# A change to a kernel

A Trainium2 kernel in raw Bass. Each change is traced through the code before it is run; then its result is given, and at the end why.

## The inputs

From the reference program:

~~~python
D_MODEL = 2048
BATCH = 1
SEQ = 256
DEPTH = 1
CHUNK = 64
D_MIX = D_MODEL
D_LRU = D_MIX // 2
D_POOL = D_MIX - D_LRU
LRU_HEADS = 16
LRU_HEAD_DIM = D_LRU // LRU_HEADS
CONV_WIDTH = 4
LRU_C = 8.0
POOL_WINDOWS = (2, 4, 8, 16)
POOL_GROUPS = len(POOL_WINDOWS)
POOL_GROUP_DIM = D_POOL // POOL_GROUPS
D_FF = ((8 * D_MODEL + 3 * 256 - 1) // (3 * 256)) * 256
N_MOD = 6
EPS = 1e-6
RET_HEADS = 4
RET_HEAD_DIM = 256
RET_WIDTH = RET_HEADS * RET_HEAD_DIM
RET_CHUNK = 128
RET_ROPE_THETA = 10000.0
MOBA_HEADS = 8
MOBA_HEAD_DIM = 128
MOBA_WIDTH = MOBA_HEADS * MOBA_HEAD_DIM
MOBA_BLOCK = 256
MOBA_TOPK = 3
MOBA_Q_CHUNK = 64
ROPE_THETA = 500000.0
ROT_DIM = MOBA_HEAD_DIM // 4
D_FF_2 = 5632
CONV_WIDTH_2 = 3
IN_SIZES = (RET_WIDTH, RET_WIDTH, RET_WIDTH, RET_WIDTH,
            MOBA_WIDTH, MOBA_WIDTH, MOBA_WIDTH,
            D_MODEL, D_MODEL)
IN_TOTAL = sum(IN_SIZES)
_drawn_inputs = setup_inputs
def setup_inputs(seed=0):
    out = dict(first_inputs(seed))
    for name, value in second_inputs(seed + 1).items():
        if name != "x":
            out[name + "_2"] = value
    return out
def setup_inputs(seed=0):
    import zlib
    import numpy as np
    out = dict(_drawn_inputs(seed))
    spreads = {}
    factors = {'g_norm_mix': 3.073,
     'b_conv': 3.804,
     'b_rg_a': 8.0,
     'b_rg_i': 8.0,
     'g_norm_ffn': 3.075,
     'ret_norm_w_2': 3.356,
     'conv_b_2': 8.0}
    for name, (base, spread) in spreads.items():
        noise = np.random.default_rng([zlib.crc32(name.encode()), seed]).standard_normal(out[name].shape)
        drawn = base * np.exp(spread * noise) if base else spread * noise
        out[name] = __import__('jax').numpy.asarray(drawn.astype(out[name].dtype))
    for name, factor in factors.items():
        out[name] = (out[name] * factor).astype(out[name].dtype)
    return out
~~~

## The kernel

This version passes the check below. Parts that the changes do not touch are left out, as marked.

~~~python
from contextlib import ExitStack
import concourse.bass as bass
import concourse.mybir as mybir
import numpy as np
F32 = mybir.dt.float32
F32R = mybir.dt.float32r
ACT = mybir.ActivationFunctionType
ALU = mybir.AluOpType
AX = mybir.AxisListType
P = 128
T = 256
D = 2048
DB = D // P
SLAB = 256
CHUNKS = 4
# ... lines 16 to 27 left out
N_MOD = 6
# ... lines 29 to 34 left out
IN_SLABS = (2 * D_LRU + D_LRU) // SLAB
OUT_SLABS = D // SLAB
IN2_SLABS = (4 * 1024 + 3 * 1024 + 2 * D) // SLAB
ADA_COLS = 1024
ADA_PARTS = N_MOD * D // ADA_COLS
ADA_FIRST = ADA_PARTS - 1
RIDE_PARTS = range(ADA_FIRST, ADA_PARTS)
ADA_ORDER = (2, 0, 3, 1, 4, 5, 8, 6, 9, 7, 10, 11)
PIECES = DB // 2
EARLY = 2
EARLY_RING = 4
LATE_SLOTS = (0, 1, 4, 5)
HALF_SLABS = 8
HALF_CHUNKS = 2 * HALF_SLABS
TENSOR_PARTS = 6
TENSOR_LAST = 6
TENSOR_PIECES = TENSOR_PARTS * PIECES + TENSOR_LAST
SUMS = [(n, k) for n in range(TENSOR_PARTS, ADA_PARTS) for k in range(2 * TENSOR_LAST if n == TENSOR_PARTS else 0, DB)]
# ... lines 53 to 59 left out
    at = [1, 1, 3, 3, 5, 5, 6, 6, 8, 8, 10, 10, 12, 12, 13, 13]
    at += [FOURS[r // 4] for r in range(TENSOR_PIECES - 4 * PIECES)]
    return at
RIDE_AT = _rides()
# ... lines 64 to 66 left out
LAST_RIDE = {n: RIDE_AT[min(PIECES * (n - EARLY + 1), len(RIDE_AT)) - 1] for n in range(EARLY, TENSOR_PARTS + 1)}
# ... lines 68 to 101 left out
def build(nc, dram, out):
    ctx = ExitStack()
    def at(name, shape, offset, dt=F32):
        return nc.alloc_sbuf_tensor_at(name, shape, dt, offset=offset)
    top = 16512
    def place(size):
        nonlocal top
        where, top = top, top + size
        return where
    raw = at("raw", [P, RAW, KT, SLAB], place(RAW * KT * SLAB * 4))
    split = at("split", [P, RING, KT, 2, SLAB], place(RING * KT * 2 * SLAB * 4), F32R)
    H_AT = place(DB * 2 * T * 4)
    h_s = at("h_s", [P, DB, 2, T], H_AT, F32R)
    MID = place(DB * 2 * T * 4)
    x_t = at("x_t", [P, DB, T], place(DB * T * 4))
    low = at("low", [P, 2, 2, T], place(2 * 2 * T * 4))
    val_at = place(2 * 2 * T * 4)
    val = at("val", [P, 2, 2, T], val_at)
    val4 = at("val4", [P, 4, T], val_at)
    par = at("par", [P, N_PARAMS], place(N_PARAMS * 4))
    mod = at("mod", [P, N_MOD * DB], place(N_MOD * DB * 4))
    ident = at("ident", [P, P], place(P * 4))
# ... lines 124 to 130 stand in the diff
    lam_p = at("lam_p", [P, LB], place(32))
    lam_8 = at("lam_8", [P, LB], place(32))
    lam_n8 = at("lam_n8", [P, LB], place(32))
    inv_n = at("inv_n", [P, 16], place(64))
    s_max = at("s_max", [P, 2], place(32))
    s_neg = at("s_neg", [P, 2], place(32))
    s_sum = at("s_sum", [P, 2], place(32))
    s_inv = at("s_inv", [P, 2], place(32))
    SSQ = place(2048)
    ssq = at("ssq", [P, 2, T], SSQ)
    RSTD = place(1024)
    rstd = at("rstd", [P, T], RSTD)
    diag = at("diag", [P, 2, P], RSTD)
    F = place(0)
# ... lines 145 to 153 left out
    g_r = at("g_r", [P, LB, T], MID + 24576)
    sig_m = at("sig_m", [P, DB, T], MID + 16384)
    WPAD = 16
# ... lines 157 to 163 stand in the diff
    part_f = at("part_f", [P, FFN_GROUPS[0], 2, 2, T], MID)
    down_0 = at("down_0", [P, DB, T], F + 24576)
    w_pool = at("w_pool_sb", [P, 4, 2, 256], MID + 8192)
    PAD = CONV - 1
    xr_pad = at("xr_pad", [P, LB, PAD + T], F + 28672)
    lru_t = at("lru_t", [P, LB, T], F + 28672)
    xc = at("xc", [P, LB, T], F + 36960)
    pool_a = at("pool_a", [P, 2, WPAD + T], F + 45152 + 2176)
    pool_b = at("pool_b", [P, 2, WPAD + T], SSQ)
    qk_m = at("qk_m", [P, MOBA_HEADS, 2, T], F)
    o_m = at("o_m", [P, MOBA_HEADS, 2, T], F, F32R)
    v_m = at("v_m", [P, 2, 1024], F + 16384)
    sig_r = at("sig_r", [P, DB, T], F + 16384)
    rope_r = at("rope_r", [P, 2, T], F + 32768)
    rope_m = at("rope_m", [ROT, 2, T], F + 34816)
    decay = at("decay", [P, RET_HEADS, T], F + 36864)
    cmask = at("cmask", [P, 3 * P], F + 40960)
    prob = at("prob", [P, 2, 3 * P], F + 42496)
    prob_t = at("prob_t", [P, 3 * P], F + 45568)
    turned_m = at("turned_m", [ROT, 2, T], F + 42496)
    PAD_2 = CONV_2 - 1
    sq_gf = at("sq_gf", [P, 2, 2, T], F + 16384)
    ssq_gf = at("ssq_gf", [P, 2, T], F + 20480)
    rstd_h = at("rstd_h", [P, T], F + 47360)
    rstd_col = at("rstd_col", [P, 2], F + 48384)
# ... lines 189 to 192 left out
    def col(name, k=0, n=1):
        a = PARAMS[name][0] + k
        return par[:, a:a + n]
    ps = ctx.enter_context(nc.psum_tensor("ps", [P, 2, 2, 512], F32))
    pm = [ctx.enter_context(nc.psum_tensor(f"pm{k}", [P, 512], F32)) for k in range(4)]
# ... lines 198 to 215 left out
    def ada_sums(n):
        return acc_ada[:, n % 2, :]
# ... lines 218 to 221 left out
    def sem(name):
        return ctx.enter_context(nc.semaphore(name))
# ... lines 224 to 238 left out
    rows_ready = sem("rows_ready")
    add_loaded = [sem(f"add_loaded{k}") for k in range(OUT_ADD_RING)]
    ada_added = sem("ada_added")
    diag_ready = sem("diag_ready")
    rstd_spread = sem("rstd_spread")
    half_done = sem("half_done")
# ... lines 245 to 251 stand in the diff
    x_updated = sem("x_updated")
    ssq_added = sem("ssq_added")
    gf_squared = sem("gf_squared")
# ... lines 255 to 313 left out
    S_IN = 0
    S_OUT = S_IN + IN_SLABS
# ... lines 316 to 334 left out
    block = ctx.enter_context(nc.Block())
    @block.sync
    def _(sp):
        sp.dma_start(par[:, :], dram["params"]).then_inc(params_loaded, 16)
        def load(pair, c, src, kt=KT):
            if not (isinstance(pair, int) and pair == 0):
                sp.wait_ge(lo_ready, 2 * CHUNKS * pair + c - RAW + 1)
            sp.dma_start(raw[:, c, 0:kt, :].rearrange("p k n -> p (k n)"), src).then_inc(raw_loaded[c], 16)
# ... lines 343 to 345 left out
        def load_ada(slot, n, i):
            part = ADA_ORDER[n]
            src = dram["w_ada"][2 * i * P:2 * i * P + 2 * P, part * ADA_COLS:(part + 1) * ADA_COLS]
            sp.dma_start(ada_slot(slot), src.rearrange("(k p) n -> p k n", p=P)).then_inc(ada_loaded[slot], 16)
        for piece in range(EARLY * PIECES):
            if piece >= EARLY_RING:
                sp.wait_ge(ada_multiplied, piece - EARLY_RING + 1)
# ... lines 353 to 355 left out
        for G in range(2, DOWN_0 + CHUNKS * OUT_SLABS):
            for r, at in enumerate(LOAD_AT):
                if at == G:
                    piece = EARLY * PIECES + r
                    slot, _, free = ada_place(piece)
                    if free > 0:
                        sp.wait_ge(ada_multiplied, free)
# ... lines 363 to 365 left out
            if G == X_AGAIN:
                sp.wait_ge(ada_multiplied, TENSOR_PIECES - 2)
                sp.dma_start(x_t[:, :, :], dram["x_fm"].rearrange("(b p) t -> p b t", p=P)).then_inc(x_loaded, 16)
            for j, at in enumerate(ADD_AT):
                if at == G - RAW:
                    where, slot, _ = add_slot(j)
                    if j == 0:
                        sp.wait_ge(chunk_used, CHUNKS * S_OUT)
                    elif j == OUT_ADDS:
                        sp.wait_ge(ada_multiplied, TENSOR_PIECES)
                    if OUT_ADD_RING <= j < OUT_ADDS:
                        sp.wait_ge(ada_added, j - OUT_ADD_RING + 1)
                    elif j >= OUT_ADDS + FFN_ADD_RING:
                        sp.wait_ge(ada_added, j - FFN_ADD_RING + 1)
                    part, k = ADA_ORDER[SUMS[j][0]], SUMS[j][1]
                    src = dram["w_ada"][k * P:(k + 1) * P, part * ADA_COLS:(part + 1) * ADA_COLS] if part < ADA_FIRST \
                        else dram["w_ada_late"][k * P:(k + 1) * P, part - ADA_FIRST]
                    sp.dma_start(where, src).then_inc(add_loaded[slot], 16)
# ... lines 384 to 388 left out
            if S < S_OUT:
                src = dram["w_in"][S, c]
            elif S < S_FFN:
                src = dram["w_out"][S - S_OUT, c]
            elif G < DOWN_0:
                half, r = divmod(G - PASS, PASS_CHUNKS)
                e, c = divmod(r, 2) if half or r >= CHUNKS else (r % 2, r // 2)
                src = (dram["w_ffn_gate"], dram["w_ffn_up"])[e % 2][e // 2, 2 * half + c]
            else:
                src = dram["w_ffn_down0"][(G - DOWN_0) // CHUNKS, (G - DOWN_0) % CHUNKS]
# ... lines 399 to 421 left out
        for j, (at, n) in enumerate(OUT_BLOCKS):
# ... lines 423 to 427 left out
    def _(pool):
        pool.memset(ones[:, :], 1.0).then_inc(constants, 1)
# ... lines 430 to 445 left out
        pool.wait_ge(evacuated, S_FFN + 2 * (2 * FFN_GROUPS[0] + OUT_SLABS) + HALF_SLABS + FFN_HALF)
# ... lines 447 to 459 left out
    def _(pe):
# ... lines 461 to 471 left out
        def multiply(G, slot, s, acts, k0, kt, first, last, tok=False, ready=None):
            pe.wait_ge(lo_ready, G + 1)
            for k in range(kt):
# ... lines 475 to 484 left out
                for b in range(2):
                    if tok:
                        mm = pe.matmul(ps[:, s, b, 0:SLAB], acts[:, k0 + k, 1, b * P:(b + 1) * P],
                                       split[:, slot, k, 0, :], start=False, stop=stop)
                    else:
                        mm = pe.matmul(ps[:, s, b, 0:T], split[:, slot, k, 1, b * P:(b + 1) * P],
                                       acts[:, k0 + k, 0, :], start=False, stop=stop)
            mm.then_inc(chunk_used, 1)
# ... lines 493 to 498 stand in the diff
            if i == 0 and n >= 2:
                pe.wait_ge(mod_ready, n - 1)
            pe.wait_ge(ada_loaded[slot], 16 * times)
# ... lines 502 to 536 stand in the diff
                pe.wait_ge(gf_added, OUT_SLABS)
                pe.matmul(pm[1][:, T:2 * T], ones[:, :], ssq_gf[:, 0, :], start=True, stop=False)
                pe.matmul(pm[1][:, T:2 * T], ones[:, :], ssq_gf[:, 1, :], start=False, stop=True)
            pe.matmul(pm[1][:, 0:T], ones[:, :], ssq[:, 0, :], start=True, stop=False)
            pe.matmul(pm[1][:, 0:T], ones[:, :], ssq[:, 1, :], start=False, stop=True).then_inc(ssq_summed, 1)
        def closing(S, s, acts, kt, n, turn):
            pe.wait_ge(evacuated, evac_count_of(S) - 1)
            for c in range(CHUNKS):
# ... lines 545 to 549 left out
                for k, b in order:
                    weights, x = split[:, c, k, :, b * P:(b + 1) * P], acts[:, c * kt + k, :, :]
                    first, last = c == 0 and k == 0, c == CHUNKS - 1 and k == kt - 1
                    pe.matmul(ps[:, s, b, 0:T], weights[:, 0, :], x[:, 0, :], start=first, stop=False)
                    pe.matmul(ps[:, s, b, 0:T], weights[:, 0, :], x[:, 1, :], start=False, stop=False)
                    mm = pe.matmul(ps[:, s, b, 0:T], weights[:, 1, :], x[:, 0, :], start=False, stop=last)
                    if last and b == 0:
                        mm.then_inc(half_done, 1)
                mm.then_inc(chunk_used, 1)
# ... lines 559 to 562 left out
            for k in range(2):
                for b, tokens in halves:
                    pe.matmul(pm[1][:, b:b + 1], ssq[:, k, tokens], ones[:, 0:1], start=(k == 0 and b == 0), stop=False)
            pe.wait_ge(half_squared, turn + 1)
            for b, tokens in halves:
                pe.matmul(pm[1][:, b:b + 1], val[:, s, 0, tokens], ones[:, 0:1], start=False, stop=False)
            pe.wait_ge(squared, OUT_SLABS * (n + 1))
            for b, tokens in halves:
                mm = pe.matmul(pm[1][:, b:b + 1], val[:, s, 1, tokens], ones[:, 0:1], start=False, stop=(b == 1))
            mm.then_inc(ssq_summed, 1)
            for b, tokens in halves:
                pe.wait_ge(diag_ready, 2 * turn + b + 1)
                pe.matmul(pm[1][:, T + b * P:T + (b + 1) * P], ones[:, :], diag[:, b, :], start=True, stop=True)\
                  .then_inc(rstd_spread, 1)
        def normed(k, n=None):
            def guard(c):
                if n is not None and c == 2:
                    sum_squares(n)
                pe.wait_ge(h_ready, DB * k + KT * (c + 1))
# ... lines 582 to 594 stand in the diff
                pe.wait_ge(side_loaded, 16 * 4)
            if q >= 1:
                pe.wait_ge(gates_read, q)
            for b in range(2):
                blk = 2 * q + b
                pe.matmul(pm[b][:, 0:T], rg_a[:, blk, :], xc[:, blk, :], start=True, stop=True)
                mm = pe.matmul(pm[b][:, T:2 * T], rg_i[:, blk, :], xc[:, blk, :], start=True, stop=True)
            mm.then_inc(gates_mm, 1)
        def pool_product(g):
# ... lines 604 to 609 left out
            for b in range(2):
                for k in range(2):
                    mm = pe.matmul(pm[0][:, b * T:(b + 1) * T], w_pool[:, g, k, b * P:(b + 1) * P],
                                   pool_x[:, g, k, WPAD:], start=(k == 0), stop=(k == 1))
            mm.then_inc(pool_mm, 1)
        def half_slab(E, after=None):
            if E >= 2:
                pe.wait_ge(evacuated, E - 1)
            for c in range(2):
                k0 = KT * (2 * (E // HALF_SLABS) + c)
# ... lines 620 to 640 left out
        def half_pairs():
            first_pair(S_FFN)
            for e in range(2, 2 * FFN_HALF):
                pe.wait_ge(evacuated, S_FFN + HALF_SLABS + e - 1)
# ... lines 645 to 694 left out
        def moba_turn(h):
# ... lines 696 to 699 left out
            for j in range(3):
                mm = pe.transpose(pm[2][:, j * P:(j + 1) * P], prob[:, h % 2, j * P:(j + 1) * P], ident[:, :])
            mm.then_inc(turned, 1)
# ... lines 703 to 710 left out
        def ret_score(h):
# ... lines 712 to 716 left out
            for k in range(2):
                mm = pe.matmul(pm[0][:, T:3 * P], qk_r[:, h, 1, k, P:T], qk_r[:, h, 0, k, P:T],
                               start=(k == 0), stop=(k == 1))
            mm.then_inc(ret_scores, 1)
        def ret_out(h):
# ... lines 722 to 725 left out
            for e in range(2):
                c0 = h * RET_DIM + e * P
                pe.matmul(pm[1][:, e * T:(e + 1) * T], v_r[:, 0, c0:c0 + P], prob[:, h % 2, 0:T], start=True, stop=False)
                mm = pe.matmul(pm[1][:, e * T + P:(e + 1) * T], v_r[:, 1, c0:c0 + P], prob[:, h % 2, T:3 * P],
                               start=False, stop=True)
            mm.then_inc(ret_mm, 1)
        def ret_sum(h):
# ... lines 733 to 736 left out
            pe.matmul(pm[2][:, 0:T], ones[:, :], val[:, 0, 1, :], start=False, stop=True).then_inc(ret_summed, 1)
        for q in range(IN2_SLABS):
# ... lines 739 to 742 left out
            if q == 2:
                pe.wait_ge(rstd_ready, 1)
                pe.wait_ge(ident_loaded, 16)
                for b in range(2):
                    mm = pe.matmul(pm[3][:, b:b + 1], rstd_h[:, b * P:(b + 1) * P], ident[:, 0:1], start=True, stop=True)
                mm.then_inc(rstd_turned, 1)
# ... lines 749 to 760 left out
        with pe.Fori(0, OUT_SLABS) as m:
            for s, acts in ((0, o_r), (1, o_m)):
                pe.wait_ge(evacuated, m * 2 + HALF_SLABS + FFN_HALF + S_MERGE + s - 1)
# ... lines 764 to 774 left out
    @block.scalar
    def _(act):
        def convert(pair, s, c, kt=KT):
# ... lines 778 to 781 left out
            act.activation(split[:, c, 0:kt, 0, :], raw[:, CHUNKS * s + c, 0:kt, :], ACT.Copy).then_inc(hi_ready, 1)
        def copy_low(E, s, used):
# ... lines 784 to 786 left out
            act.activation(low[:, s, :, :], ps[:, s, :, T:2 * T], ACT.Copy).then_inc(low_copied, 1)
        offset = [HALF_SLABS]
        def turn(pair, s, mid=None, kt_next=KT, closes=False):
            for c in range(CHUNKS):
                if s == 0:
                    convert(pair, 1, c, kt_next)
                elif not (closes and c == CHUNKS - 1):
                    convert(pair + 1, 0, c, kt_next)
                if mid is not None:
                    mid(c)
# ... lines 797 to 811 stand in the diff
                k_h, dst, gains = pre
                for b in range(2 * j, 2 * j + 2):
                    act.activation(dst[:, b, 0, :], x_t[:, b, :], ACT.Copy, scale=gains[:, b:b + 1]).then_inc(norm_hi, 1)
                if k_h == 2:
                    for b in range(2):
                        sq = act.activation(sq_gf[:, j % 2, b, :], x_t[:, 2 * j + b, :], ACT.Square,
                                            scale=col("g_norm_final", 2 * j + b))
# ... lines 819 to 832 left out
        def norm_block(k, shift, b):
            act.wait_ge(norm_t, DB * k + b + 1)
            act.activation(h_s[:, b, 0, :], scaled(k, b), ACT.Identity,
                           bias=mod[:, shift * DB + b:shift * DB + b + 1]).then_inc(norm_hi, 1)
        act.wait_ge(params_loaded, 16)
        act.activation(c_act[:, :], col("c", 0, DB), ACT.Silu).then_inc(c_ready, 1)
# ... lines 839 to 841 left out
                act.wait_ge(ssq_added, j - 1)
            act.activation(val[:, j % 2, :, :], x_t[:, 2 * j:2 * j + 2, :], ACT.Square).then_inc(squared, 1)
# ... lines 844 to 852 stand in the diff
            norm_block(0, 0, b)
            if b in (5, 7):
                convert(0, 0, (b + 1) // 2 - (b > 1))
        def half_turn(E, mid=None):
            for c in range(2):
# ... lines 858 to 866 stand in the diff
                        norm_block(0, 0, b)
                if mid is not None:
                    mid(c)
            copy_low(E, E % 2, 2 * E + 2)
        for E in range(HALF_SLABS):
            half_turn(E)
        def sigmoids(q):
            act.wait_ge(gates_mm, q + 1)
            for b in range(2):
                blk = 2 * q + b
                act.activation(gate_r[:, blk, :], pm[b][:, 0:T], ACT.Sigmoid, bias=col("b_rg_a", blk))
                last = act.activation(gate_i[:, blk, :], pm[b][:, T:2 * T], ACT.Sigmoid, bias=col("b_rg_i", blk))
            last.then_inc(gates_read, 1)
        def lru_decay(half):
# ... lines 881 to 886 left out
            for blk in range(4 * half, 4 * half + 4):
                last = act.activation(gate_r[:, blk, :], gate_r[:, blk, :], ACT.Exp, scale=lam_8[:, blk:blk + 1])
# ... lines 889 to 896 stand in the diff
                    lru_decay(q - 6)
                if c == 0 and q in (8, 9):
# ... lines 899 to 909 left out
        def gelu(j):
            act.wait_ge(evacuated, HALF_SLABS + 8 + j + 1)
            act.activation(val[:, j % 2, :, :], val[:, j % 2, :, :], ACT.Gelu_apprx_tanh).then_inc(gelu_ready, 1)
        def y_high(j):
            act.wait_ge(y_full, j + 1)
            act.activation(mid_s[:, LB + 2 * j:LB + 2 * j + 2, 0, :], xc[:, 2 * j:2 * j + 2, :], ACT.Copy).then_inc(y_hi, 1)
        def pool_high(g):
# ... lines 917 to 919 left out
            for b in range(2):
                ins = act.activation(mid_s[:, 2 * g + b, 0, :], pm[0][:, b * T:(b + 1) * T], ACT.Copy,
                                     scale=col("ls_pool", 2 * g + b))
            ins.then_inc(pool_hi, 1)
        for q in range(IN_SLABS):
            if q < HALF_SLABS:
                half_turn(HALF_SLABS + q, first_mid(q))
# ... lines 927 to 930 left out
        act.activation(s_inv[:, :], inv_n[:, 0:2], ACT.Sqrt)
        for q in range(OUT_SLABS):
# ... lines 933 to 939 stand in the diff
        for b in range(LB):
            norm_block(1, 3, b)
        def half_pairs():
            for i in range(2 * PASS_CHUNKS):
                G, e = PASS + i, i // 2
# ... lines 945 to 951 stand in the diff
                        norm_block(1, 3, b)
                E = S_FFN + HALF_SLABS + e
# ... lines 954 to 956 left out
                if i in (2, 3):
                    copy_low(S_FFN + HALF_SLABS + i - 2, i - 2, G + 1)
                elif i >= CHUNKS and i % 2 == 1:
                    copy_low(E, e % 2, G + 1)
        def ffn(first, n_sq, pre=None):
            for g, gu, n, down, kt, pairs in groups(first):
                def hidden_pair(i, kt_next=KT, mid=None):
                    pair = i + gu // 2
                    def up_mid(c):
# ... lines 966 to 968 left out
                        elif c == 0:
# ... lines 970 to 1017 left out
        def moba_copy(h):
# ... lines 1019 to 1021 left out
            act.activation(prob_t[:, :], pm[2][:, 0:3 * P], ACT.Copy).then_inc(prob_copied, 1)
        def moba_high(h):
            act.wait_ge(moba_mm, h + 1)
            act.activation(o_m[:, h, 0, :], pm[3][:, 0:T], ACT.Copy).then_inc(moba_hi, 1)
# ... lines 1026 to 1032 left out
        def ret_high(h):
            act.wait_ge(ret_full, h + 1)
            act.activation(o_r[:, 2 * h:2 * h + 2, 0, :], val[:, 0, :, :], ACT.Copy).then_inc(ret_hi, 1)
# ... lines 1036 to 1052 left out
        for q in range(IN2_SLABS):
# ... lines 1054 to 1058 left out
            if q >= 28:
                k = q - 28
                sg, j = (sig_r, k) if k < 8 else (sig_m, k - 8)
                act.wait_ge(evacuated, HALF_SLABS + FFN_HALF + S_IN2 + q + 1)
                act.activation(sg[:, 2 * j:2 * j + 2, :], val[:, q % 2, :, :], ACT.Sigmoid).then_inc(act_done, 1)
        for m in range(OUT_SLABS):
# ... lines 1065 to 1074 left out
            act.activation(h_s[:, 2 * m:2 * m + 2, 0, :], val[:, 0, :, :], ACT.Copy).then_inc(merged_hi, 1)
# ... lines 1076 to 1082 left out
    def _(dve):
        steps = Steps()
        def own(ins):
            ins.then_inc(dve_step, 1)
            dve.wait_ge(dve_step, steps.next())
# ... lines 1088 to 1093 left out
        def evacuate(E, s, dst, scale=None, plus=None):
            dve.wait_ge(low_copied, E + 1 - unsplit[0])
            both = low[:, s, :, :]
            if plus is not None:
                own(dve.tensor_tensor(both, ps[:, s, :, 0:T], both, ALU.add))
                ins = dve.tensor_tensor(dst, both, plus, ALU.add)
            elif scale is None:
                ins = dve.tensor_tensor(dst, ps[:, s, :, 0:T], both, ALU.add)
            else:
                own(dve.tensor_tensor(both, ps[:, s, :, 0:T], both, ALU.add))
                if scale == "columns":
# ... lines 1105 to 1110 left out
        offset = [HALF_SLABS]
        def turn(pair, s, dst, mid=None, kt_next=KT, scale=None, plus=None):
# ... lines 1113 to 1116 left out
                    convert(pair + 1, 0, c, kt_next)
                if mid is not None:
                    mid(c)
# ... lines 1120 to 1129 stand in the diff
                    (n, k), sums = SUMS[j], ada_sums(SUMS[j][0])
                    piece, slot, times = add_slot(j)
# ... lines 1132 to 1160 stand in the diff
            dve.wait_ge(squared, OUT_SLABS * n + j + 1)
            if j == 0:
                dve.tensor_copy(ssq[:, :, :], val[:, 0, :, :]).then_inc(ssq_added, 1)
            else:
                dve.wait_ge(ssq_added, SSQ_BEFORE[n] + j)
                dve.tensor_tensor(ssq[:, :, :], ssq[:, :, :], val[:, j % 2, :, :], ALU.add).then_inc(ssq_added, 1)
        def closing_residual(n, s, gate, turn):
            for b in range(2):
                if b == 0:
                    dve.wait_ge(half_done, turn + 1)
                else:
                    dve.wait_ge(chunk_used, CHUNKS * (S_OUT + OUT_SLABS if n == 1 else S_END))
                xs = x_t[:, DB - 2 + b, :]
                if gate is None:
                    ins = dve.tensor_tensor(xs, ps[:, s, b, 0:T], xs, ALU.add)
                else:
                    ins = dve.scalar_tensor_tensor(out=xs, in0=ps[:, s, b, 0:T],
                                                   scalar=mod[:, gate * DB + DB - 2 + b:gate * DB + DB - 1 + b],
                                                   in1=xs, op0=ALU.mult, op1=ALU.add)
# ... lines 1180 to 1184 left out
        def closing_rms(n, turn, between=lambda: None):
            dve.wait_ge(ssq_summed, n + 1)
            dve.tensor_scalar(s_sum[:, :], pm[1][:, 0:2], 1.0 / D, EPS, ALU.mult, ALU.add).then_inc(var_ready, 1)
# ... lines 1188 to 1212 left out
        def norm_low(k, shift, b):
            dve.wait_ge(norm_hi, DB * k + b + 1)
            dve.scalar_tensor_tensor(out=h_s[:, b, 1, :], in0=scaled(k, b),
                                     scalar=mod[:, shift * DB + b:shift * DB + b + 1],
                                     in1=h_s[:, b, 0, :].bitcast(F32), op0=ALU.add, op1=ALU.subtract).then_inc(h_ready, 1)
        def norm(k, shift, blocks, after=lambda b: None):
# ... lines 1219 to 1226 left out
        def residual(S, gate, k, dst_val):
            for b in range(2):
                xs = x_t[:, 2 * k + b, :]
                if gate is None:
                    ins = dve.tensor_tensor(xs, xs, dst_val[:, b, :], ALU.add)
                else:
                    ins = dve.scalar_tensor_tensor(out=xs, in0=dst_val[:, b, :],
# ... lines 1234 to 1242 stand in the diff
        dve.nop().then_inc(rows_ready, 1)
        dve.wait_ge(x_loaded, 16)
        for j in range(OUT_SLABS):
            add_squares(0, j)
        inv_rms(0)
        lam = col("lru_lambda", 0, LB)
# ... lines 1249 to 1251 left out
        own(dve.tensor_scalar(lam_z[:, :], lam_e[:, :], 2.0, None, ALU.add))
# ... lines 1253 to 1256 left out
        for n in (15, 13, 11, 9, 7, 5, 3):
            own(dve.scalar_tensor_tensor(out=lam_p[:, :], in0=lam_p[:, :], scalar=1.0 / n, in1=lam_q[:, :],
                                         op0=ALU.add, op1=ALU.mult))
        own(dve.scalar_tensor_tensor(out=lam_p[:, :], in0=lam_p[:, :], scalar=1.0, in1=lam_z[:, :],
                                     op0=ALU.add, op1=ALU.mult))
        own(dve.tensor_scalar(lam_e[:, :], lam, 0.0, None, ALU.min))
        own(dve.scalar_tensor_tensor(out=lam_z[:, :], in0=lam_p[:, :], scalar=-2.0, in1=lam_e[:, :],
                                     op0=ALU.mult, op1=ALU.add))
# ... lines 1265 to 1276 left out
        dve.wait_ge(mod_ready, 1)
# ... lines 1278 to 1282 left out
        dve.wait_ge(mod_ready, 2)
# ... lines 1284 to 1289 left out
        for E in range(HALF_SLABS):
            for c in range(2):
                half_converts(E, c)
                G = 2 * E + c
                if G == LAST_RIDE[2] + 3:
                    dve.wait_ge(mod_ready, 3)
# ... lines 1296 to 1299 left out
                if G == LAST_RIDE[3] + 1:
                    finish_ada(3)
                    dve.wait_ge(mod_ready, 4)
# ... lines 1303 to 1307 left out
        def conv(q):
            for j in range(CONV):
                tap = CONV - 1 - j
                for b in range(2):
                    blk = 2 * q + b
                    src = xr_pad[:, blk, tap:tap + T]
# ... lines 1314 to 1322 left out
        def multiplier(half):
# ... lines 1324 to 1327 left out
            dve.scalar_tensor_tensor(out=lru_t[:, r, :].rearrange("p b t -> p (b t)"), in0=buf.rearrange("p b t -> p (b t)"),
                                     scalar=1.0, in1=lru_t[:, r, :].rearrange("p b t -> p (b t)"),
                                     op0=ALU.add, op1=ALU.mult).then_inc(mult_sq, 1)
# ... lines 1331 to 1349 left out
        def windows(g):
# ... lines 1351 to 1353 left out
            src, n = x, 1
            for j in range(g + 1):
                dst = bufs[j % 2]
                own(dve.tensor_tensor(dst[:, :, WPAD:], src[:, :, WPAD:], src[:, :, WPAD - n:WPAD - n + T], ALU.add))
                src, n = dst, 2 * n
# ... lines 1359 to 1417 left out
        def add_gf_squares(j):
# ... lines 1419 to 1421 left out
            else:
                dve.wait_ge(gf_added, j)
                dve.tensor_tensor(ssq_gf[:, :, :], ssq_gf[:, :, :], sq_gf[:, j % 2, :, :], ALU.add).then_inc(gf_added, 1)
        def residual_turn(S, k, gate, n_norm, pair, s, kt_next=KT, mid=None, last=False, pre=None):
            two = pre is not None and pre[0] == 2
            end = n_norm == 4
            late = two and k == OUT_SLABS - 1
# ... lines 1429 to 1452 left out
            if k == OUT_SLABS - 1:
                if pre is not None:
                    pre_low(pre, k)
                if late:
# ... lines 1457 to 1460 left out
        def out_mid(q):
            def mid(c):
                if c == 0 and q == 0:
                    y_low(3)
                finish_rides(CHUNKS * (S_OUT + q) + c)
            return mid
        dve.wait_ge(mod_ready, 6)
        dve.wait_ge(x_loaded, 32)
# ... lines 1469 to 1475 stand in the diff
        convert(S_FFN // 2, 0, CHUNKS - 1)
        def conv_2(s, i):
            base = s * FB
            for j in range(CONV_2):
                tap = CONV_2 - 1 - j
                for b in range(2):
                    src = up_pad[:, s, b, tap:tap + T]
# ... lines 1483 to 1485 left out
                    if j == 0:
                        bias = par[:, bass.ds(k + PARAMS["conv_b_2"][0], 1)]
                        ins = dve.tensor_scalar(dst, src, w, bias, ALU.mult, ALU.add)
                    else:
                        ins = dve.scalar_tensor_tensor(out=dst, in0=src, scalar=w, in1=dst, op0=ALU.mult, op1=ALU.add)
# ... lines 1491 to 1493 left out
        def half_pairs(hidden):
            for i in range(2 * PASS_CHUNKS):
                G, e = PASS + i, i // 2
                ahead = G + RING
                convert(ahead // (2 * CHUNKS), ahead // CHUNKS % 2, ahead % CHUNKS)
# ... lines 1499 to 1511 stand in the diff
                        norm_low(1, 3, b)
                if G == LAST_ADD[9] + 5:
                    dve.wait_ge(h_ready, 2 * DB)
                    own(dve.tensor_tensor(gain[:, :], col("g_norm_final", 0, DB), col("attn_norm_w_2", 0, DB), ALU.mult))
                E = S_FFN + HALF_SLABS + e
                if i in (2, 3):
                    evacuate(S_FFN + HALF_SLABS + i - 2, i - 2, part_f[:, 0, i - 2, :, :])
                elif i >= CHUNKS and i % 2 == 1:
# ... lines 1520 to 1526 left out
        def ffn(first, n_sq, gate, mid_s=mid_s, pre=None):
            scale = rstd if first == S_FFN2 else None
            for g, gu, n, down, kt, pairs in groups(first):
# ... lines 1530 to 1555 left out
                if first == S_FFN and g == 0:
                    half_pairs(hidden)
                    offset[0] = HALF_SLABS + FFN_HALF
# ... lines 1559 to 1572 left out
                    steps.enter(i - done, per)
                    hidden_pair(i)
                steps.leave(n - 1 - done)
# ... lines 1576 to 1582 stand in the diff
                            steps.enter(i, 2)
                        for s in range(2):
                            turn(i + down // 2, s, val[:, s, :, :], plus=down_0[:, bass.ds(i * 4 + 2 * s, 2), :] if two else None)
                            for b in range(2):
                                k = i * 4 + (2 * s + b)
                                xs = x_t[:, bass.ds(k, 1), :].rearrange("p b t -> p (b t)")
                                if gate is None:
                                    dve.tensor_tensor(xs, xs, val[:, s, b, :], ALU.add)
                                else:
                                    dve.scalar_tensor_tensor(out=xs, in0=val[:, s, b, :],
                                                             scalar=mod[:, bass.ds(k + gate * DB, 1)],
                                                             in1=xs, op0=ALU.mult, op1=ALU.add)
# ... lines 1595 to 1602 left out
        def final_x(k):
            for b in range(2 * k, 2 * k + 2):
                dve.scalar_tensor_tensor(out=x_t[:, b, :], in0=x_t[:, b, :], scalar=col("g_norm_final", b),
                                         in1=rstd[:, :], op0=ALU.mult, op1=ALU.mult)
        def rotate_m(j):
# ... lines 1608 to 1616 left out
            dve.tensor_tensor(xs, xs, t, ALU.add).then_inc(rotated, 1)
# ... lines 1618 to 1650 left out
        def ret_variance(h):
            dve.wait_ge(ret_summed, h + 1)
            dve.tensor_scalar(rstd[:, :], pm[2][:, 0:T], 1.0 / RET_DIM, EPS, ALU.mult, ALU.add).then_inc(ret_var, 1)
# ... lines 1654 to 1724 left out
        for m in range(OUT_SLABS):
# ... lines 1726 to 1740 left out
            dve.tensor_tensor(val[:, 0, :, :], val[:, 0, :, :], val[:, 1, :, :], ALU.add).then_inc(merged_t, 1)
# ... lines 1742 to 1751 left out
        for at, n in OUT_BLOCKS:
# ... lines 1753 to 1804 left out
        at = 0
# ... lines 1806 to 1809 left out
def kernel(**inputs):
# ... lines 1811 to 1814 left out
    dram = {k[3:]: nc.dram_tensor(k, v.shape, F32, kind="ExternalInput").ap() for k, v in arrays.items()}
# ... lines 1816 to 1819 left out
~~~

## The check

Each version is built for the chip and then run in the instruction-level simulator with its race detector on. The run must end, and the outputs must be finite and agree with the reference within bounds. A version can fail by a data race, a semaphore race, a deadlock, NaN or inf, wrong values, a read of memory that it has not written, or a refusal by the build. The simulator fills memory that was never written with NaN and refuses most reads of bytes that still belong to an earlier tile. The race detector takes semaphore waits and drains, with what follows from them, as order. Queue order serves between TensorE's matmuls and transposes, except in the row-tile case below; on another engine it does not order a compute instruction's write after an earlier compute instruction's read, whatever the distance. It also counts as data races, when nothing orders them, two engines on one PSUM bank and 32-partition quadrant, reads included; two matmuls from different row tiles of one tiling mode into one bank and quadrant; and two Pool instructions in which different Q7 cores both read or both write the same 16 partitions, the cores being counted from each operand's start partition. A wait on an engine's compute instruction covers its earlier compute instructions. Most reads of SBUF or PSUM bytes last written under another tensor's name are refused, padding included.

## Change 1, to the kernel above

~~~diff
--- before.py
+++ after.py
@@ -124,7 +124,6 @@
     ones = at("ones", [P, P], place(P * 4))
     gain = at("gain", [P, DB], place(DB * 4))
     c_act = at("c_act", [P, DB], place(DB * 4))
-    sel = at("sel", [P, 2], place(32))
     lam_e = at("lam_e", [P, LB], place(32))
     lam_z = at("lam_z", [P, LB], place(32))
     lam_q = at("lam_q", [P, LB], place(32))
@@ -157,7 +156,8 @@
     ride = at("ride", [P, 2, 2, ADA_COLS], F)
     ride_2 = at("ride_2", [P, 2, 2, ADA_COLS], MID + 16384)
     pool_x = at("pool_x", [P, 4, 2, WPAD + T], F + 16384)
-    row = at("row", [P, 512], F + 25088)
+    turned_ada = at("turned_ada", [P, SLAB], F + 25088)
+    turned_gt2 = at("turned_gt2", [P, SLAB], RSTD)
     add_out = at("add_out", [P, OUT_ADD_RING, ADA_COLS], H_AT)
     add_ffn = at("add_ffn", [P, FFN_ADD_RING, ADA_COLS], F)
     acc_ada = at("acc_ada", [P, 2, ADA_COLS], F + 16384)
@@ -245,7 +245,7 @@
     x_half = sem("x_half")
     half_squared = sem("half_squared")
     ada_multiplied = sem("ada_multiplied")
-    row_copied = sem("row_copied")
+    ada_summed = sem("ada_summed")
     ada_turned = sem("ada_turned")
     mod_ready = sem("mod_ready")
     squared = sem("squared")
@@ -493,6 +493,15 @@
         offset = [HALF_SLABS]
         def evac_count_of(S):
             return S + offset[0]
+        def by_quadrant(wide, late=False):
+            if late:
+                return wide.rearrange("k (g q j) -> k g j q", g=4, j=8)
+            return wide.rearrange("k (j g q) -> k g j q", j=8, g=4)
+        def quadrants(n, weights, wide, start, stop):
+            for g in range(4):
+                mm = pe.matmul(pm[2 + n % 2][32 * g:32 * g + 1, 0:SLAB].rearrange("p (j q) -> p j q", j=8),
+                               weights, wide[:, g, :, :], start=start, stop=stop)
+            return mm
         def multiply_ada(piece):
             n, i = piece // PIECES, piece % PIECES
             slot, times, _ = ada_place(piece)
@@ -502,35 +511,20 @@
             src = ada_slot(slot)
             for e in range(2):
                 k = 2 * i + e
-                for h in range(2):
-                    g = 32 * (2 * h + e)
-                    mm = pe.matmul(pm[2 + n % 2][g:g + 1, :], c_act[:, k:k + 1], src[:, e, 512 * h:512 * h + 512],
-                                   start=(i == 0), stop=(piece == TENSOR_PIECES - 1 or i == PIECES - 1))
+                mm = quadrants(n, c_act[:, k:k + 1], by_quadrant(src[:, e, :]), k == 0, n < TENSOR_PARTS and k == DB - 1)
             mm.then_inc(ada_multiplied, 1)
-        def turn_ada(n):
-            pe.wait_ge(row_copied, n + 1)
-            for j in range(4):
-                mm = pe.matmul(pm[2 + n % 2][:, 2 * j:2 * j + 2], row[:, j * P:(j + 1) * P], sel[:, :],
-                               start=True, stop=True)
-            mm.then_inc(ada_turned, 1)
-        def turn_sums(n):
+        def multiply_sums(n):
             pe.wait_ge(ada_added, sums_done(n))
-            pe.wait_ge(mod_ready, n)
-            sums = ada_sums(n + (n == ADA_PARTS - 1))
-            for j in range(8):
-                block = sums[:, j * P:(j + 1) * P]
-                mm = pe.matmul(pm[3 - n % 2][:, j:j + 1], block, ones[:, 0:1], start=True, stop=True)
-            mm.then_inc(ada_turned, 1)
+            pe.wait_ge(mod_ready, n - 1)
+            mm = quadrants(n, ones[:, 0:1], by_quadrant(ada_sums(n), late=n == ADA_PARTS - 1), n > TENSOR_PARTS, True)
+            mm.then_inc(ada_summed, 1)
         def ride_along(G):
             for r, at in enumerate(RIDE_AT):
                 if at == G:
                     multiply_ada(EARLY * PIECES + r)
-            for n, at in LAST_RIDE.items():
-                if at + (1 if n == 3 else 2 if n == 2 else 3) == G:
-                    turn_ada(n)
             for n, at in LAST_ADD.items():
                 if at + (3 if G < PASS else 2) == G:
-                    turn_sums(n)
+                    multiply_sums(n)
         def sum_squares(n):
             pe.wait_ge(ssq_added, SSQ_BEFORE[n] + OUT_SLABS)
             if n == 2:
@@ -582,13 +576,11 @@
             return guard
         pe.wait_ge(constants, 1)
         pe.wait_ge(c_ready, 1)
-        pe.wait_ge(rows_ready, 7)
+        pe.wait_ge(rows_ready, 3)
         for piece in range(EARLY * PIECES):
             multiply_ada(piece)
             if piece == 4:
                 sum_squares(0)
-            if piece % PIECES == PIECES - 1:
-                turn_ada(piece // PIECES)
         def gates(q):
             pe.wait_ge(conv_ready, q + 1)
             if q == 0:
@@ -797,15 +789,6 @@
             S = 2 * pair + s
             if not closes:
                 copy_low(S + offset[0], s, CHUNKS * S + CHUNKS)
-        def copy_row(n):
-            act.wait_ge(ada_multiplied, min(PIECES * (n + 1), TENSOR_PIECES))
-            if n >= 1:
-                act.wait_ge(ada_turned, n)
-            act.activation(row[:, :], pm[2 + n % 2][:, :], ACT.Copy).then_inc(row_copied, 1)
-        def copy_rides(G):
-            for n, at in LAST_RIDE.items():
-                if at + 1 == G and n != 3:
-                    copy_row(n)
         def square(n, j, pre=None):
             act.wait_ge(x_updated, OUT_SLABS * (n - 1) + j + 1)
             if pre is not None:
@@ -844,9 +827,7 @@
         root(0)
         act.wait_ge(lam_abs, 1)
         act.activation(lam_e[:, :], lam_p[:, :], ACT.Exp, scale=-1.0).then_inc(lam_exp, 1)
-        copy_row(0)
         convert(0, 0, 0)
-        copy_row(1)
         convert(0, 0, 1)
         act.wait_ge(mod_ready, 2)
         for b in range(LB):
@@ -858,9 +839,6 @@
                 G = 2 * E + c
                 ahead = G + RING
                 convert(ahead // (2 * CHUNKS), ahead // CHUNKS % 2, ahead % CHUNKS)
-                copy_rides(G)
-                if G == LAST_RIDE[3]:
-                    copy_row(3)
                 if G == LAST_RIDE[3] + 1:
                     act.wait_ge(mod_ready, 4)
                     for b in range(LB, DB):
@@ -889,8 +867,6 @@
             last.then_inc(decays, 1)
         def first_mid(q):
             def mid(c):
-                if q >= HALF_SLABS:
-                    copy_rides(CHUNKS * (S_IN + q) + c)
                 if c == 1 and 2 <= q <= 5:
                     sigmoids(q - 2)
                 if c == 1 and q in (6, 7):
@@ -933,7 +909,6 @@
             def mid(c):
                 if c == 0 and q >= 1:
                     square(1, q - 1)
-                copy_rides(CHUNKS * (S_OUT + q) + c)
             turn((S_OUT + q) // 2, q % 2, mid, closes=q == OUT_SLABS - 1)
         closing_squares(1, 1, 0)
         convert(S_FFN // 2, 0, CHUNKS - 1)
@@ -945,7 +920,7 @@
                 ahead = G + RING
                 convert(ahead // (2 * CHUNKS), ahead // CHUNKS % 2, ahead % CHUNKS)
                 if G == LAST_ADD[9] + 4:
-                    act.wait_ge(mod_ready, 11)
+                    act.wait_ge(mod_ready, 10)
                 if G in (LAST_ADD[9] + 4, LAST_ADD[9] + 5):
                     half = (G - LAST_ADD[9] - 4) * LB // 2
                     for b in range(LB + half, LB + half + LB // 2):
@@ -1120,10 +1095,15 @@
             evacuate(2 * pair + s + offset[0], s, dst, scale, plus)
         def finish_ada(n):
             part = ADA_ORDER[n]
+            if n < TENSOR_PARTS:
+                dve.wait_ge(ada_multiplied, PIECES * (n + 1))
+            else:
+                dve.wait_ge(ada_summed, n - TENSOR_PARTS + 1)
+            columns = turned_ada if n < ADA_PARTS - 2 else turned_gt2
+            dve.transpose(columns[:, :], pm[2 + n % 2][:, 0:SLAB]).then_inc(ada_turned, 1)
             dve.wait_ge(ada_turned, n + 1)
-            dve.tensor_tensor(mod[:, part * 8:part * 8 + 8].rearrange("p (h j) -> p h j", h=2),
-                              pm[2 + n % 2][:, 0:8].rearrange("p (j h) -> p h j", h=2),
-                              col("b_ada", part * 8, 8).rearrange("p (h j) -> p h j", h=2), ALU.add).then_inc(mod_ready, 1)
+            dve.tensor_tensor(mod[:, part * 8:part * 8 + 8], columns[:, :].rearrange("p (j q) -> p j q", j=8)[:, :, 0],
+                              col("b_ada", part * 8, 8), ALU.add).then_inc(mod_ready, 1)
         def add_rides(G):
             for j, at in enumerate(ADD_AT):
                 if at == G:
@@ -1132,29 +1112,16 @@
                     dve.wait_ge(add_loaded[slot], 16 * times)
                     if j == 0 or SUMS[j - 1][0] < n:
                         dve.tensor_scalar(sums, piece, c_act[:, k:k + 1], None, ALU.mult).then_inc(ada_added, 1)
-                    elif j == len(SUMS) - 1:
-                        dve.wait_ge(ada_added, j)
-                        pj = dict(p=P, j=8)
-                        dve.scalar_tensor_tensor(out=ada_sums(n + 1).rearrange("q (j p) -> q p j", **pj),
-                                                 in0=piece.rearrange("q (p j) -> q p j", **pj), scalar=c_act[:, k:k + 1],
-                                                 in1=sums.rearrange("q (p j) -> q p j", **pj),
-                                                 op0=ALU.mult, op1=ALU.add).then_inc(ada_added, 1)
                     else:
                         dve.wait_ge(ada_added, j)
                         dve.scalar_tensor_tensor(out=sums, in0=piece, scalar=c_act[:, k:k + 1], in1=sums,
                                                  op0=ALU.mult, op1=ALU.add).then_inc(ada_added, 1)
             for n, at in LAST_ADD.items():
                 if at + (4 if G < PASS else 3) == G:
-                    part = ADA_ORDER[n]
-                    dve.wait_ge(ada_turned, n + 2)
-                    here = mod[:, part * 8:part * 8 + 8]
-                    if n == TENSOR_PARTS:
-                        dve.wait_ge(mod_ready, n + 1)
-                    dve.tensor_tensor(here, pm[3 - n % 2][:, 0:8], here if n == TENSOR_PARTS else col("b_ada", part * 8, 8),
-                                      ALU.add).then_inc(mod_ready, 1)
+                    finish_ada(n)
         def finish_rides(G):
             for n, at in LAST_RIDE.items():
-                if at + (3 if n == 2 else 4) == G and n != 3:
+                if at + (3 if n == 2 else 4) == G and n != 3 and n < TENSOR_PARTS:
                     finish_ada(n)
             add_rides(G)
         def add_squares(n, j):
@@ -1234,9 +1201,6 @@
                                                    scalar=mod[:, gate * DB + 2 * k + b:gate * DB + 2 * k + b + 1],
                                                    in1=xs, op0=ALU.mult, op1=ALU.add)
             return ins
-        own(dve.memset(sel[:, :], 0.0))
-        for g in range(4):
-            dve.memset(sel[32 * g:32 * g + 1, g // 2:g // 2 + 1], 1.0).then_inc(rows_ready, 1)
         for k in range(2, 4):
             dve.memset(pm[k][:, :], 0.0).then_inc(rows_ready, 1)
         dve.wait_ge(c_ready, 1)
@@ -1469,7 +1433,7 @@
         for q in range(OUT_SLABS):
             residual_turn(S_OUT + q, q, 2, 1, (S_OUT + q) // 2, q % 2, mid=out_mid(q))
         dve.wait_ge(ident_loaded, 16)
-        dve.wait_ge(mod_ready, 9)
+        dve.wait_ge(mod_ready, 8)
         modulated_gain(4, "g_norm_ffn", 0, LB)
         closing_rms(1, 0)
         norm(1, 3, range(LB))
@@ -1499,13 +1463,13 @@
                 finish_rides(G)
                 late = G - LAST_ADD[8] - 4
                 if late == 0:
-                    dve.wait_ge(mod_ready, 10)
+                    dve.wait_ge(mod_ready, 9)
                     modulated_gain(4, "g_norm_ffn", LB, LB)
                 if 0 <= late < 4:
                     for b in range(LB + 2 * late, LB + 2 * late + 2):
                         norm_scaled(1, b).then_inc(norm_t, 1)
                 if G == LAST_ADD[9] + 4:
-                    dve.wait_ge(mod_ready, 11)
+                    dve.wait_ge(mod_ready, 10)
                 if G in (LAST_ADD[9] + 4, LAST_ADD[9] + 5):
                     half = (G - LAST_ADD[9] - 4) * LB // 2
                     for b in range(LB + half, LB + half + LB // 2):
@@ -1576,7 +1540,7 @@
                 hidden_pair(n - 1, kt)
                 two = g == 1 and gate is not None
                 if two:
-                    dve.wait_ge(mod_ready, ADA_PARTS + 1)
+                    dve.wait_ge(mod_ready, ADA_PARTS)
                 if g < len(FFN_GROUPS) - 1:
                     with dve.Fori(0, OUT_SLABS // 2) as i:
                         if two:
~~~

### Trace

1. The diff, hunk by hunk.
- `sel` (32 bytes) goes.
- `row` [P,512] at F+25088 goes. `turned_ada` [P,256] takes F+25088, and `turned_gt2` [P,256] takes RSTD.
- Semaphore `row_copied` becomes `ada_summed`.
- PE: `by_quadrant` and `quadrants` are added; `multiply_ada` writes rows 0/32/64/96 of `pm[2 + n % 2]`, columns 0..255. `turn_ada` goes and `turn_sums` becomes `multiply_sums`.
- PE start: `rows_ready` 7 becomes 3.
- ACT: `copy_row`, `copy_rides` and their calls go; one `mod_ready` wait drops from 11 to 10.
- DVE: `finish_ada` transposes PSUM to SBUF and adds the bias. The last sum is taken in place, and the tail of `add_rides` calls `finish_ada`. `finish_rides` skips n = 6.
- DVE: the `sel` memsets go; `mod_ready` waits drop 9→8, 10→9, 11→10 and ADA_PARTS+1→ADA_PARTS.

2. Does the new layout give the right column? For a normal part, `"k (j g q) -> k g j q"` sends element j*128+32g+q to row 32g, column 32j+q. The Vector transpose, by the Trainium skill's VectorE page, turns independent 32×32 blocks. So out[32g+q, 32j] is in[32g, 32j+q], the value for partition p = 32g+q and block j. `columns[...]"p (j q) -> p j q"[:, :, 0]` picks exactly that, and it lands in `mod[:, part*8+j]`. First: g=0, j=0, q=0 is element 0. Middle: g=2, j=3, q=5 is element 453 = 3*128+69, at partition 69. Last: element 1023, at partition 127, j=7.

3. The late part is n=11, `ADA_ORDER[11]` = 11 = ADA_FIRST, loaded from `w_ada_late`. The removed code read `"q (p j) -> q p j"`, so element p*8+j is block j of partition p. The new `"k (g q j) -> k g j q"` takes g*256+q*8+j = (32g+q)*8+j, which agrees. Its sums now stay in `ada_sums(11)`, slot 1, as `multiply_sums` reads.

4. Operand legality. The output `[32g:32g+1, 0:256]` viewed [1,8,32] is 256 fp32, half a bank. The moving operand is [128,8,32] and the weights [128,1]; M=1 at starts 0, 32, 64, 96 was the earlier start set too (`g = 32 * (2 * h + e)`). The transpose reads PSUM and writes SBUF with 4-byte elements on VectorE, which can do both; only one tensor input is from PSUM. The Trainium skill names no dtype limit for it.

5. Are the other 31 rows of each block defined? `dve.memset(pm[k][:, :], 0.0)` covers both banks for k=2,3. An M=1 matmul leaves inactive partitions' data alone, so they stay zero, and the transpose reads no unwritten row. `rows_ready`: two memsets plus `dve.nop()` give 3, matching the wait; the old 4+2+1 = 7 agrees. The memsets increment themselves, so 3 requires both.

6. Accumulation flags. `start` is k==0 for each g; the PSUM page makes the zero region bank × written quadrants, so four starts in four quadrants do not clear each other. For n<6 stop comes at k=15. For n=6 pieces 48..53 cover k=0..11 with stop False, then `multiply_sums(6)` passes start = (6 > 6) = False, stop True, adding k=12..15. For n≥7 start is True.
Could `multiply_sums(6)` precede the last n=6 piece? The passing DVE code finished ride 6 at LAST_RIDE[6]+4 and, at LAST_ADD[6]+4, waited `mod_ready` 7, which only that finish gives. Hence LAST_RIDE[6] ≤ LAST_ADD[6], and on PE LAST_ADD[6]+3 (or +2) comes after.
Row n=6 lives in `pm[2]`; parts 7 and 8 use `pm[3]`, then `pm[2]` after a wait.

7. Bank sharing between PE and DVE. Part n reuses the bank of n-2. `multiply_ada` keeps `pe.wait_ge(mod_ready, n - 1)` at i==0, and `multiply_sums` waits `mod_ready` n-1. The (n-1)th increment is finish(n-2), issued after its transpose has completed through `dve.wait_ge(ada_turned, n + 1)`. For n=6 that is 5, finish(4); n=7: 6, finish(5); n=11: 10, finish(9). The transpose reads only after `ada_multiplied` 8(n+1) (8, 16, ..., 48 for n=5) or `ada_summed` n-5 (1 for n=6, 6 for n=11). No pair overlaps in a bank.

8. Counts of `mod_ready`. Twelve finishes now against thirteen. Norm low half needs parts 8 (n=6) and 6 (n=7): 8. Part 9 (n=8): 9. Part 7 (n=9): 10. Parts 10 and 11: 12 = ADA_PARTS. The unchanged `mod_ready, 6` covers parts up to n=5, which holds gates 4 and 5. All agree. The bias is now added once for n=6 too.

9. Deadlock? DVE finishes at LAST_ADD+4 (or +3) need PE at +3 (or +2), which needs DVE adds at LAST_ADD and finish(n-2). Early parts: DVE needs PE pieces of n, which need finish(n-2). The removed ACT stage only shortens the chain; `finish_ada(3)` at LAST_RIDE[3]+1 needs PE trip LAST_RIDE[3] only. No cycle appears.

10. Reuse of `turned_ada` by consecutive parts: does the transpose of n+1 write over a read by the bias add of n with no order? Queue order on DVE does not serve. n=0→1 and 1→2: `mod_ready` 1 and 2 are waited on DVE. Then `mod_ready, 3` at LAST_RIDE[2]+3 and `mod_ready, 4` after `finish_ada(3)`. 5→6: `mod_ready, 6`. For 4→5 and 6→9, `mod_ready` waits do not sit between every pair, but later DVE completions are waited: `own(...)` steps, `ssq_added` and `ada_added, j`, each covering earlier DVE instructions. In particular add j of part n+1 waits add j-1. FOURS and ADD_AT are left out, so the exact trip of each wait cannot be fixed; sixteen chained adds per part make an uncovered pair unlikely.

11. Who else owns those bytes? `pool_x` is 4*2*272*4 = 8704, ending at F+25088 exactly. `acc_ada` ends at F+24576. `turned_ada` ends at F+26112, below `xr_pad` at F+28672. `down_0` covers it from F+24576, but is written in the down pass, after DVE's `mod_ready` 10 wait, and only n ≤ 9 use `turned_ada`. Lines 145 to 153 are left out.

12. `turned_gt2` lies over `rstd` and `diag`. If `norm_scaled(1, b)`, whose body is left out, reads `rstd`, its last reads for norm 1 are at G up to LAST_ADD[9]+5. Is n=10's transpose later, and ordered? It runs at LAST_ADD[10]+3, sixteen adds after LAST_ADD[9]. The reads feed `norm_t`, ACT's `norm_hi` and DVE's `norm_low`, and `h_ready, 2 * DB` is waited at LAST_ADD[9]+5; that orders them if LAST_ADD[10] is at least LAST_ADD[9]+3. The table is left out. The first FFN has `scale = None`, so nothing else printed reads `rstd` until norm 2, which follows the `mod_ready, ADA_PARTS` wait. PE's reads of `diag` come before norm 1's `norm_scaled` calls.
n=10→11 on `turned_gt2` is covered by the `ada_added` chain as in step 10.

13. `acc_ada` slots: part n+2's first `tensor_scalar` overwrites the slot PE reads for n. DVE's `finish_ada(n)` waits `ada_summed`, as it formerly waited `ada_turned` in the same trip, so that order survives the rename. Removing the separate slot for the last sum adds only an in-place update, elementwise at equal addresses.

14. Weighing. Values, flags, bank order and counts all close. The riskiest new access is the write of `turned_gt2` over `rstd`, closed by `dve.wait_ge(h_ready, 2 * DB)` as long as part 10's adds span a few chunks; next is reuse of `turned_ada`. Either would show as a data race. The forecast is a pass.

Verdict before the run: it passes the check (chance of passing: 79 in 100).

### Result

The version passed the check. It also gave the right result on a Trainium2 chip.

## Why change 1 passed

A near version read memory that it had not written, or went out of bounds:

~~~text
RuntimeError: Attempt to read data for sbuf tensor down_0_95 (id: 52) accessed memory that's potentially conflicting with
  - turned_ada_90 (line 105, 
~~~

From that version to this one:

~~~diff
--- before.py
+++ after.py
@@ -158,4 +158,5 @@
     pool_x = at("pool_x", [P, 4, 2, WPAD + T], F + 16384)
     turned_ada = at("turned_ada", [P, SLAB], F + 25088)
+    turned_gt2 = at("turned_gt2", [P, SLAB], RSTD)
     add_out = at("add_out", [P, OUT_ADD_RING, ADA_COLS], H_AT)
     add_ffn = at("add_ffn", [P, FFN_ADD_RING, ADA_COLS], F)
@@ -1099,7 +1100,8 @@
             else:
                 dve.wait_ge(ada_summed, n - TENSOR_PARTS + 1)
-            dve.transpose(turned_ada[:, :], pm[2 + n % 2][:, 0:SLAB]).then_inc(ada_turned, 1)
+            columns = turned_ada if n < ADA_PARTS - 2 else turned_gt2
+            dve.transpose(columns[:, :], pm[2 + n % 2][:, 0:SLAB]).then_inc(ada_turned, 1)
             dve.wait_ge(ada_turned, n + 1)
-            dve.tensor_tensor(mod[:, part * 8:part * 8 + 8], turned_ada[:, :].rearrange("p (j q) -> p j q", j=8)[:, :, 0],
+            dve.tensor_tensor(mod[:, part * 8:part * 8 + 8], columns[:, :].rearrange("p (j q) -> p j q", j=8)[:, :, 0],
                               col("b_ada", part * 8, 8), ALU.add).then_inc(mod_ready, 1)
         def add_rides(G):
~~~

The fragile point is where the transposed block lands. `down_0` holds 16 blocks of 1024 bytes from F+24576 to F+40960. `turned_ada` at F+25088 to F+26112 lies inside it, over the second half of block 0 and the first half of block 1.

Group 0's down pass fills `down_0`, and group 1's reads it back through `plus=down_0[...]`. Parts 10 and 11 need only be finished by `dve.wait_ge(mod_ready, ADA_PARTS)`, which stands before group 1's down pass, so their transposes can fall after `down_0` is written. In the near version every part went to `turned_ada`. The run then refused a read of `down_0_95` against `turned_ada_90`; the late writer is likely part 10 or 11, since the message names no part.

The line that keeps it right is `columns = turned_ada if n < ADA_PARTS - 2 else turned_gt2`. Parts 10 and 11 go to the 1024 bytes at RSTD, and part 9 and earlier are finished before the `mod_ready` 10 wait inside `half_pairs`, ahead of the down pass. The first FFN has `scale = None`, so no printed line there reads `rstd`.

The deciding rule is the check's: most reads of SBUF or PSUM bytes last written under another tensor's name are refused. The version also gave the right result on a chip.

The trace in hindsight. Step 11 decided it: it places `turned_ada` inside `down_0` and notes that "only n ≤ 9 use `turned_ada`", which is exactly what the near version lacked. Step 12 then checks the new home at RSTD.

Step 10 is false in "sixteen chained adds per part": `SUMS` gives part 6 only k = 12 to 15, four adds, and parts 0 to 5 none; sixteen holds for parts 7 to 11. The pair 5→6 is covered separately by `mod_ready, 6`.

Step 12 misplaces the `norm_scaled(1, b)` calls: the printed code makes them at G from LAST_ADD[8]+4 to LAST_ADD[8]+7, and what runs at LAST_ADD[9]+4 and LAST_ADD[9]+5 is `norm_low(1, 3, b)`. Its ordering argument through `h_ready, 2 * DB` is not changed by this.

Steps 10 and 12 rested on the left-out tables `ADD_AT` and `LAST_ADD`, and step 10 ended on "unlikely". The pass shows that the checker found no race in either reuse.

To carry over. When a scratch tile is moved over bytes shared with other tensors, list its last writer in the schedule and check it against every tensor that lives across that moment, here `down_0` between two down passes.
